# A change to a kernel

A Trainium2 kernel in raw Bass. Each change is traced through the code before it is run; then its result is given, and at the end why.

## The inputs

From the reference program:

~~~python
D_MODEL = 1024
BATCH = 1
SEQ = 512
DEPTH = 2
GRID_W = 64
CTX_LEN = 256
EPS = 1e-6
F_MIN = 1e-6
A_HEAD_DIM = 128
A_HEADS = D_MODEL // (2 * A_HEAD_DIM)
A_WIDTH = A_HEADS * A_HEAD_DIM
HGRN_CHUNK = 64
B_GROUPS = 4
B_WIDTH = D_MODEL - A_WIDTH
B_GROUP_DIM = B_WIDTH // B_GROUPS
B_CHUNK = 128
EV_IN = 5 * A_WIDTH + 2 * B_WIDTH
C_WIDTH = D_MODEL // 4
C_GROUPS = 4
C_GROUP_DIM = C_WIDTH // C_GROUPS
MLA_V_DIM = 128
MLA_HEADS = (D_MODEL - C_WIDTH) // MLA_V_DIM
MLA_NOPE = 128
MLA_ROPE = 64
MLA_QK = MLA_NOPE + MLA_ROPE
Q_LORA = 384
KV_LORA = 256
OD_IN = C_WIDTH + Q_LORA + KV_LORA + MLA_ROPE
ROPE_THETA = 10000.0
ATTN_BLOCK = 128
D_FF = 2816
CONV_W = 3
HEAD_DIM = 64
MIX_WIDTH = D_MODEL
A_HEADS_2 = MIX_WIDTH // 2 // HEAD_DIM
A_PATTERNS = ((128, 1), (512, 4), (2048, 16))
B_HEADS = MIX_WIDTH // 2 // (2 * HEAD_DIM)
C_HEADS = MIX_WIDTH // HEAD_DIM
C_KV_HEADS = C_HEADS // 4
C_HALF_WINDOW = 128
Q_BLOCK = 128
A_WIDTH_2 = A_HEADS_2 * HEAD_DIM
def setup_inputs(seed=0):
    out = dict(first_inputs(seed))
    for name, value in second_inputs(seed + 1).items():
        if name != "x":
            out[name + "_2"] = value
    return out
def setup_inputs(seed=0):
    import zlib
    import numpy as np
    out = dict(_drawn_inputs(seed))
    spreads = {}
    factors = {'ctx': 6.542,
     'norm_mix_w': 7.765,
     'norm_ffn_w': 6.514,
     'ev_onorm_w': 8.0,
     'ev_vnorm_w': 8.0,
     'ev_bs': 3.59,
     'od_qa_norm_w': 8.0,
     'od_w_qb': 2.852,
     'od_kva_norm_w': 8.0,
     'od_q_norm_w': 8.0,
     'od_k_norm_w': 8.0,
     'ffn_conv_b': 8.0,
     'ada_b_2': 4.487,
     'norm_g_2': 5.438,
     'diff_lq1_2': 8.0,
     'diff_lk1_2': 8.0,
     'diff_lq2_2': 8.0,
     'diff_lk2_2': 8.0,
     'diff_subln_g_2': 8.0,
     'c_sink_2': 5.434}
    for name, (base, spread) in spreads.items():
        noise = np.random.default_rng([zlib.crc32(name.encode()), seed]).standard_normal(out[name].shape)
        drawn = base * np.exp(spread * noise) if base else spread * noise
        out[name] = jnp.asarray(drawn.astype(out[name].dtype))
    for name, factor in factors.items():
        out[name] = (out[name] * factor).astype(out[name].dtype)
    return out
~~~

## The kernel

This version passes the check below. Parts that the changes do not touch are left out, as marked.

~~~python
from contextlib import ExitStack
import itertools
import numpy as np
import concourse.bass as bass
from concourse import mybir
F32 = mybir.dt.float32
F32R = mybir.dt.float32r
U32 = mybir.dt.uint32
ALU = mybir.AluOpType
ACT = mybir.ActivationFunctionType
AX = mybir.AxisListType
P = 128
# ... lines 13 to 22 left out
HEADS_M = 6
# ... lines 24 to 32 left out
CONST = dict(ident=P, ones=P, ones64=P, rot=P, masks=2 * (len(LEVELS) + 1) * P, scan=T + 1, pick=12)
VECS = dict(
# ... lines 35 to 46 left out
MODS = [(b, l, 3 * c) for b, n in ((0, 16), (1, 8)) for l in range(2) for c in range(n)]
ADA_COLS = 3 * P
FIRST_MODS = 6
ADA_SLOTS = 4
ADA_BANK = 7
ROUND_MODS = (len(MODS) - FIRST_MODS) // 2
SPLIT = dict(
    win0=(10, D), win1=(10, D), wmlp=(8, D), wout0=(8, D), up0=(2 * FT, D), down0=(FT, D), winM=(8, D), qb=(9, 3 * P), kvb=(6, 4 * P), woutM=(8, D),
    up1=(2 * FT, D), down1=(FT, D), winE=(32, D), woutE=(8, D), winC=(20, D), woutC=(8, D),
)
SPLIT_BEFORE, _n = {}, 0
for _name, (_k, _) in SPLIT.items():
    SPLIT_BEFORE[_name] = _n
    _n += _k
B8 = tuple(range(8))
B5 = tuple(range(5))
V_RUNS = dict(
    win0=((6, 2, 4, 256, 12, 6),), win1=((6, 2, 4, 256, 12, 6),), wmlp=((2, 2, 4, 256, 4, 6), (4, 2, 4, 256, 7, 6)),
    winE=((8, 4, 2, 512, 8, 4), (20, 4, 2, 512, 20, 4)), winC=((10, 2, 4, 256, 10, 4),),
)
LAST_SUM = dict(
    win0=lambda k: 2 * k + 1 if k < 6 else 14 + 2 * (k - 7), win1=lambda k: 2 * k + 1 if k < 6 else 14 + 2 * (k - 7),
    wmlp=lambda k: (1, 3, 6, 6, 9, 9, 11, 13)[k], wout0=lambda k: 2 * k + 1, winM=lambda k: k if k < 5 else 2 * k - 4, qb=lambda k: k, kvb=lambda k: 7 * (k // 2) + (6 if k % 2 else 3),
    woutM=lambda k: k, winE=lambda k: k, woutE=lambda k: 2 * (k - 3) + 1 if k < 6 else k, winC=lambda k: k, woutC=lambda k: k,
)
SUMS = dict(
    adaT=(FIRST_MODS, (4, 5)), n0=(4, (0, 1, 2, 3)), win0=(19, B5), hgS0=(30, B5), hgK0=(13, (5,)), hgU0=(12, (6,)), ro0=(5, (5, 6)),
# ... lines 74 to 80 stand in the diff
    n4=(2, (2, 3)), n4d=(2, (4, 5)), winE=(32, B8), aS=(32, (0, 1, 2, 3)), aT=(32, (4, 5)), aV=(4, (6,)), aL=(4, (7,)),
    bS=(32, (0, 1, 2, 3)), bT=(16, (4, 5)), bV=(4, (6,)), bL=(4, (7,)), nB=(5, (6, 7)), woutE=(8, B8),
    n5=(2, (6, 7)), n5d=(2, (4, 5)), winC=(20, B8), cS=(64, (0, 1, 2, 3)), cT=(64, (4, 5)), cV=(8, (6,)), cL=(8, (7,)), woutC=(8, B8),
    n6=(2, B8),
)
def uses(table, n_rings, ring):
    total, out = [0] * n_rings, {}
    for name, row in table.items():
        n, places = row[0], row[ring]
        out[name] = {b: total[b] for b in places}
        for k in range(n):
            total[places[k % len(places)]] += 1
    return out
BANK_USED = uses(SUMS, 8, 1)
def bank_use(stage, k, loops=0):
    ring = SUMS[stage][1]
    b = ring[k % len(ring)]
    return b, loops + (BANK_USED[stage][b] + k // len(ring))
BANKS_BEFORE = {}
_n = [0] * 8
for _name, (_k, _places) in SUMS.items():
    BANKS_BEFORE[_name] = list(_n)
    for _j in range(_k):
        _n[_places[_j % len(_places)]] += 1
NORM_STAGES = [x for x in SUMS if x in ("n0", "ro0", "ro1", "n1", "n2", "nlat", "nqk", "n3", "n4", "nB", "n5", "n6")]
# ... lines 106 to 112 stand in the diff
U_HALF = S // 2 + 2
U_SIZE = KT * 2 * U_HALF
PAIRS = dict(a=4, b=4, c=8)
PAIRS_BEFORE = dict(a=0, b=4, c=8)
UNITS_BEFORE = dict(a=0, b=16, c=32)
BANDED_ORDER = [8 * a + r + 4 * x for a in range(2) for r in range(4) for x in range(2)]
class Step:
    def __init__(self, eng, sem):
        self.eng, self.sem, self.n = eng, sem, 0
    def mark(self, ins):
        self.n += 1
        ins.then_inc(self.sem, 1)
        return self.n
    def link(self, ins):
        self.eng.wait_ge(self.sem, self.mark(ins))
    def settle(self):
        if self.n:
            self.eng.wait_ge(self.sem, self.n)
def hgrn_steps():
    out = []
    for i in range(3):
        fwd = (4, 5) if i == 0 else (2 * i - 2, 2 * i - 1)
        bwd = (5, 4) if i == 0 else (5 - 2 * i, 4 - 2 * i)
        out += [(0, fwd, i), (1, bwd, i)]
    return out
def two_blocks(nc, dram, out):
    with ExitStack() as ctx:
# ... lines 140 to 173 left out
        LOW_AT = dict(n1=24 * T, n2=15 * T, n3=24 * T, n4=32 * S + 64, n5=32 * S + 64)
        LOW = {at: (parts(f"h_low{at}", ARENA_AT + at, KT, S), parts(f"h_ctx_low{at}", ARENA_AT + at + KT * S, KT, CTX))
               for at in sorted(set(LOW_AT.values()))}
        U_AT = dict(n2=(24 * T, 24 * T + U_SIZE), n3=(16 * S, 16 * S + U_SIZE), n4=(24 * S, 32 * S + 64 + KT * S),
# ... lines 178 to 213 left out
        def carve(*shapes, at=0):
            views = []
            for shape in shapes:
                n = int(np.prod(shape))
                v = arena[:, at:at + n]
                if len(shape) > 1:
                    names = [f"d{i}" for i in range(len(shape))]
                    v = v.rearrange(f"p ({' '.join(names)}) -> p {' '.join(names)}",
                                    **dict(zip(names[1:], shape[1:])))
# ... lines 223 to 236 left out
        bank_full = [sem(f"bank_full{b}") for b in B8]
        bank_free = [sem(f"bank_free{b}") for b in B8]
# ... lines 239 to 266 left out
        def open_bank(eng, stage, k, loops=0):
# ... lines 268 to 273 left out
        def await_sums(eng, stage, k, loops=0):
# ... lines 275 to 277 left out
        def taken(ins, stage, k):
            ins.then_inc(bank_free[bank_use(stage, k)[0]], 1)
        def await_taken(eng, stage, k, loops=0):
            b, used = bank_use(stage, k, loops)
            eng.wait_ge(bank_free[b], used + 1)
        def await_all_taken(eng, stage, n=None):
# ... lines 284 to 286 left out
        def split_use(stage, k, pairs=0):
            n = SPLIT_BEFORE[stage] + k
            return n % 2, pairs + n // 2
        def load_split(eng, stage, k, row, pairs=0):
# ... lines 291 to 315 left out
        def await_spent(eng, stage, k, pairs=None):
# ... lines 317 to 333 left out
        def split_hi(stage, k, pairs=0, spent=None):
# ... lines 335 to 341 left out
            nc.scalar.activation(WH[p][:, 0:L], RAW[p][:, 0:L], ACT.Copy).then_inc(w_hi, 1)
        def split_lo(stage, k, pairs=0):
            p, _ = split_use(stage, k, pairs)
            L = SPLIT[stage][1]
            nc.gpsimd.wait_ge(w_hi, 2 * pairs + (SPLIT_BEFORE[stage] + k + 1))
            for at in range(0, L, L // 2):
                to = slice(at, at + L // 2)
                ins = nc.gpsimd.tensor_tensor(WL[p][:, to], RAW[p][:, to], WH[p][:, to].bitcast(F32), ALU.subtract)
            ins.then_inc(raw_spent[p], 1)
        def await_parts(eng, stage, k, pairs=0):
# ... lines 352 to 386 left out
        def batches(stage):
            return BATCHED[stage] if stage in BATCHED else [(k,) for k in range(len(ITEMS[stage]))]
# ... lines 389 to 392 left out
        def mean_sum(stage, b):
            return ("nqkM", b) if stage == "nqk" else (stage, batches(stage)[b][0] + b)
        def spread_sum(stage, k):
            return (stage, k) if stage == "nqk" else (stage, k + batch_of(stage, k) + 1)
# ... lines 397 to 410 left out
        def square_at(stage, k, j):
            u = square_use(stage, k, j) % NSQ
            return (arena[:, WK_AT + u * S:WK_AT + (u + 1) * S] if stage == "ro0" else SQ[:, u, :])[:, 0:item_width(stage, k)]
# ... lines 414 to 416 left out
        def pool_square(stage, k, j):
            to, x = square_place(nc.gpsimd, stage, k, j), ITEMS[stage][k][0][j]
            nc.gpsimd.tensor_tensor(to, x, x, ALU.mult).then_inc(sq_ready, 1)
# ... lines 420 to 432 left out
        def mean(pe, stage, k, some=None):
            n, srcs, g = item_width(stage, k), ITEMS[stage][k][0], groups(stage, k)
            b = batch_of(stage, k)
            batch = batches(stage)[b]
            ones = C("ones64")[:, 0:P:64] if g == 2 else C("ones")[:, 0:1]
            at = column_at(stage, k)
            tiles_ = [KT - 2, KT - 1] if stage in LAST_APART else [KT - 1] if stage in ADDED else range(1, KT, 2) if (stage, k) in PAIRED else range(len(srcs))
            now = tiles_ if some is None else some
            begins = k == batch[0] and now[0] == tiles_[0]
            bank = open_bank(pe, *mean_sum(stage, b)) if begins else bank_ap(*mean_sum(stage, b))
            for j in now:
                if stage in ADDED and not (stage in LAST_APART and j == KT - 1):
                    await_square_used(pe, square_use(stage, k, j))
                    src = added(stage, k)
                else:
                    if (stage, k) in PAIRED:
                        pe.wait_ge(sq_pair, pair_no(stage, k, j) + 1)
                    else:
                        pe.wait_ge(sq_ready, square_no(stage, k, j) + 1)
                    src = square_at(stage, k, j)
                for t in range(n // P):
                    ins = nc.tensor.matmul(bank[:, at + g * t:at + g * t + g], src[:, t * P:(t + 1) * P], ones,
                                           start=(begins and j == tiles_[0] and t == 0), stop=(j == tiles_[-1]),
                                           skip_group_check=True)
                if k == batch[-1] and j == tiles_[-1]:
                    sums_done(ins, *mean_sum(stage, b))
                elif stage not in ADDED:
                    ins.then_inc(sq_used, 1)
        def batch_columns(stage, b):
            return sum(columns(stage, k) for k in batches(stage)[b])
        def root(stage, b):
            i = batch_no(stage, b)
            if i >= 2:
                x, y = [(x, y) for x in NORM_STAGES for y in range(len(batches(x)))][i - 2]
                await_sums(nc.scalar, *spread_sum(x, batches(x)[y][-1]))
            bank = await_sums(nc.scalar, *mean_sum(stage, b))
            n = batch_columns(stage, b)
            widths = [ITEMS[stage][k][1][1] for k in batches(stage)[b]]
            at = 0
            for width, same in itertools.groupby(batches(stage)[b], lambda k: ITEMS[stage][k][1][1]):
                m = sum(columns(stage, k) for k in same)
                ins = nc.scalar.activation(RS[:, i % 2, at:at + m], bank[:, at:at + m], ACT.Sqrt, bias=small[:, 0:1],
                                           scale=1.0 / width)
                at += m
            assert at == n
            taken(ins, *mean_sum(stage, b))
        def invert(stage, b):
            i, n = batch_no(stage, b), batch_columns(stage, b)
            r, hi, lo = (x[:, i % 2, 0:n] for x in (RS, RH, RL))
            await_taken(nc.vector, *mean_sum(stage, b))
            nc.vector.reciprocal(r, r).then_inc(r_step, 1)
            nc.vector.wait_ge(r_step, 2 * i + 1)
            nc.vector.tensor_copy(hi, r).then_inc(r_step, 1)
            nc.vector.wait_ge(r_step, 2 * i + 2)
            nc.vector.tensor_tensor(lo, r, hi.bitcast(F32), ALU.subtract).then_inc(r_ready, 1)
# ... lines 488 to 502 left out
        def scale_tile(stage, k, j, tick=None):
# ... lines 504 to 527 left out
        def shift_high(stage, k, between=None):
# ... lines 529 to 546 left out
        def scale_parted(stage, k):
            if stage not in ("n0", "n1"):
                invert(stage, k)
# ... lines 550 to 561 left out
        def u_shifts(norm):
            at = dict(n2=mod[:, 1, 0:KT, 0:1], n3=mod[:, 1, 24:24 + KT, 0:1], n4=mod2[:, 0, 0:KT].unsqueeze(2),
# ... lines 564 to 567 left out
        def u_high(norm, tiles_):
            srcs, _, gains = ITEMS[norm][0][0:3]
            for k in tiles_:
                if k == 0:
                    nc.scalar.activation(UNS[norm][0][:, :, 0, S // 2:U_HALF], u_shifts(norm), ACT.Copy).then_inc(u_hi, 1)
# ... lines 573 to 605 left out
        def unscaled_two(pe, norm):
            if (norm, 0) in PAIRED:
                unscaled_sums(pe, norm, 0, [(KT - 1, lambda: mean(pe, norm, 0, range(KT // 2 + 1, KT, 2)))])
                unscaled_sums(pe, norm, 1, [(4, lambda: spread(pe, norm, 0))])
            else:
                unscaled_sums(pe, norm, 0, [(5, lambda: mean(pe, norm, 0))])
# ... lines 612 to 648 left out
        def split_features(pe, stage, c, sums, g, kt, width, src, segs, ready=None, loops=0, pairs=0):
# ... lines 650 to 734 left out
        def part_high(x, s, some=range(KT)):
            for k in some:
                nc.scalar.activation(in_part(x, s, k, 0), H[s][:, k, :], ACT.Copy).then_inc(part_hi, 1)
# ... lines 738 to 816 left out
        def qk_items():
            heads = [(M_QN[:, h, :], C("ones"), P, V("qn", 0)) for h in range(6)]
            heads += [(M_QP[:, j, :], C("ones64"), 64, V("qp", 0)) for j in range(3)]
# ... lines 820 to 833 left out
        DOWN_BEFORE = dict(down0=0, down1=RUN - 1)
# ... lines 835 to 841 left out
        (M_C, M_QL, M_KV, M_PE, M_QN, M_QP, M_KN, M_V, M_P, M_T, M_COS, M_SIN) = carve(
# ... lines 843 to 854 left out
        def m_parts(what, x):
# ... lines 856 to 859 left out
            if what == "q":
                return M_QN[:, x, :], SQR[:, 2 * (x % 2), :], SQR[:, 2 * (x % 2) + 1, :]
            return M_QP[:, x, :], M_TH[x], M_TL[x]
# ... lines 863 to 872 left out
        BIAS_N = dict(a=896, b=896, c=384)
        BIAS_PAIR = dict(a=2 * 896, b=896, c=2 * 384)
# ... lines 875 to 878 left out
        e_sink = sem("e_sink")
        SINKS = small[:, 24:40]
        lam_sem = sem("lam_sem")
        def key_tiles(kind, i):
            return range(4) if kind != "c" else range(max(0, i - 1), min(4, i + 2))
        def earlier(kind, u, lag):
            if u >= lag:
                return kind, u - lag
            return ("a", 4 * PAIRS["a"] + u - lag) if kind == "b" else None
        def turned_sum(kind, u, x):
            return u if kind == "b" else 2 * u + x
        def await_values(eng, kind, u):
            p, i = divmod(u, 4)
            if i == 3:
                await_sums(eng, kind + "V", p)
            else:
                eng.wait_ge(e_val, 3 * (PAIRS_BEFORE[kind] + p) + i + 1)
        def scores_place(kind, u, x):
            return E_SP[:, (2 * (UNITS_BEFORE[kind] + u) + x) % 6, 0:P * len(key_tiles(kind, u % 4))]
        def turned_place(kind, u, x):
            return E_T[:, u % 2, x, 0:len(key_tiles(kind, u % 4)), :]
        def column(tile, kind, u, x):
            p, i = divmod(u, 4)
            return tile[:, (PAIRS_BEFORE[kind] + p) % 2, i, x:x + 1]
        ITEMS = dict(
            n0=modulated(0, 0, (0, 1), "n0"), ro0=readout_items(0), ro1=readout_items(1), n1=modulated(0, 1, (0, 1), "n1"),
            n2=modulated(1, 0, (0, 1), "n2"), nlat=lat_items(), nqk=qk_items(), n3=modulated(1, 1, (0,), "n3"),
# ... lines 906 to 913 stand in the diff
                for k in batch:
                    mean(pe, stage, k)
                for k in before:
                    spread(pe, stage, k)
                before = batch
            for k in before:
                spread(pe, stage, k)
        def roots(stage):
            for b, batch in enumerate(batches(stage)):
                for k in batch:
                    for j in range(len(ITEMS[stage][k][0])):
                        square(stage, k, j)
                if b:
                    root(stage, b - 1)
            root(stage, len(batches(stage)) - 1)
        def scales(stage):
            for b, batch in enumerate(batches(stage)):
                invert(stage, b)
                for k in batch:
                    scale(stage, k)
        block = ctx.enter_context(nc.Block())
        @block.sync
        def _(sp):
            sp.dma_start(vecs[:, :], dram["vecs"]).then_inc(const_in, 16)
            sp.dma_start(const[:, :], dram["const"]).then_inc(const_in, 16)
            sp.dma_start(XL, dram["xl"]).then_inc(x_in, 16)
            sp.dma_start(XC, dram["xc"]).then_inc(x_in, 16)
# ... lines 941 to 985 left out
            for stage, (n, _) in SPLIT.items():
                if stage in ("win0", "win1", "wmlp"):
                    continue
# ... lines 989 to 1001 left out
                if stage == "winM":
                    await_all_taken(sp, "down0")
                    await_sums(sp, "winM", 1)
# ... lines 1005 to 1023 left out
        def _(pe):
# ... lines 1025 to 1054 left out
            for g in range(FIRST_MODS):
# ... lines 1056 to 1058 left out
                for k in range(2):
                    if g == 3:
                        mean(pe, "n0", k)
# ... lines 1062 to 1164 left out
            def ffn(l, segs, norm, after):
# ... lines 1166 to 1180 left out
                for x in range(2):
# ... lines 1182 to 1208 left out
                    if x:
                        mean(pe, after, 0, range(1, KT // 2, 2))
# ... lines 1211 to 1234 left out
            project_both()
            means(pe, "n1")
            ffn(0, (0, 1), "n1", "n2")
            unscaled_two(pe, "n2")
            g = 2
            for c in range(2, 8):
                for s in range(2 if c >= 5 else 1):
                    g = split_features(pe, "winM", c, "winM", g, KT, P, h_parts("n2"), (s,),
                                       ready=h_there(pe, "n2") if c in (2, 5) else None)
                    if c == 6 and s == 0:
                        mean(pe, "nlat", 0, (2,))
                    if c == 7:
                        mean(pe, "nlat", 1 + s)
                if c in (2, 3):
                    mean(pe, "n2", 1, range(KT // 2 * (c - 2), KT // 2 * (c - 1)))
                if c == 4:
                    spread(pe, "n2", 1)
                if c == 5:
                    mean(pe, "nlat", 0, (0, 1))
                if c == 6:
                    spread(pe, "nlat", 0)
            for c in range(9):
                split_features(pe, "qb", c, "qb", c, 3, P, lambda s, k: (QLH[:, k, :], QLL[:, k, :]), (0,),
                               ready=(lambda s, k: pe.wait_ge(lat_lo, k + 1)) if c == 0 else None)
                if c == 0:
                    for k in range(3, 5):
                        mean(pe, "nlat", k)
# ... lines 1262 to 1267 stand in the diff
            sums_done(nc.tensor.matmul(bank[:, :], C("rot"), M_PE[:, 0, 0:S], start=True, stop=True), "ropek", 0)
            for h in range(6):
                wh, wl = await_parts(pe, "kvb", h)
                MM = nc.tensor.matmul
                if h % 2 == 0:
                    for j in range(2):
                        for s, (_, n) in enumerate(SEGS):
                            bank = open_bank(pe, "kvb", key_sum(h + j, s))[:, 0:n]
                            for k in range(2):
                                hi, lo = seg_of(KVH, k, s), seg_of(KVL, k, s)
                                cols = slice((2 * k + j) * P, (2 * k + j + 1) * P)
                                MM(bank, wh[:, cols], hi, start=(k == 0), stop=False)
                                MM(bank, wh[:, cols], lo, start=False, stop=False)
                                ins = MM(bank, wl[:, cols], hi, start=False, stop=(k == 1))
                            sums_done(ins, "kvb", key_sum(h + j, s))
                else:
                    for t in range(6):
                        g = 7 * (h // 2) + 4 + t // 2
                        bank = bank_ap("kvb", g) if t % 2 else open_bank(pe, "kvb", g)
                        to = bank[:, t % 2 * 2 * P:(t % 2 + 1) * 2 * P]
                        for k in range(2):
                            hi, lo = (x[:, k, t * P:(t + 1) * P] for x in (KVH, KVL))
                            cols = slice(2 * k * P, 2 * (k + 1) * P)
                            MM(to, hi, wh[:, cols], start=(k == 0), stop=False)
                            MM(to, lo, wh[:, cols], start=False, stop=False)
                            ins = MM(to, hi, wl[:, cols], start=False, stop=(k == 1))
                        if t % 2:
                            sums_done(ins, "kvb", g)
                for k in QK_MEANS[h]:
                    mean(pe, "nqk", k)
                for k in QK_SPREADS[h]:
                    spread(pe, "nqk", k)
            for k in QK_MEANS[6]:
                mean(pe, "nqk", k)
# ... lines 1302 to 1307 left out
            for k in QK_SPREADS[6]:
                spread(pe, "nqk", k)
            for j in range(3):
                bank = open_bank(pe, "ropeq", j)
                await_taken(pe, *spread_sum("nqk", 6 + j))
                sums_done(nc.tensor.matmul(bank[:, :], C("rot"), M_QP[:, j, :], start=True, stop=True), "ropeq", j)
# ... lines 1314 to 1322 left out
            await_all_taken(pe, "nqk")
# ... lines 1324 to 1326 left out
            units = [(h, i) for h in range(HEADS_M) for i in range(4)]
# ... lines 1328 to 1391 left out
            def attention(kind):
                n = 4 * PAIRS[kind]
                Q, K, VT = dict(a=(E_QA, E_KA, E_VA), b=(E_QB, E_KB, E_VB), c=(C_Q, C_K, C_V))[kind]
# ... lines 1395 to 1478 left out
            for h in range(4):
                mean(pe, "nB", h)
            half_sums(1)
            for h in range(4):
                spread(pe, "nB", h)
# ... lines 1484 to 1499 left out
        def _(act):
# ... lines 1501 to 1509 left out
            def mod_row(g):
                act.wait_ge(ada_sums, g + 1)
                A(ADA_ROW[:, row_place(g), :], ps[:, ADA_BANK, 0:ADA_COLS], ACT.Copy).then_inc(ada_row, 1)
# ... lines 1513 to 1519 left out
            for k in range(2):
                root("n0", k)
# ... lines 1522 to 1527 left out
            def y_high(y, to, n):
                for k in range(KT):
                    A(to[:, k, :], y[:, k, 0:n], ACT.Copy).then_inc(y_hi, 1)
            def hgrn(r):
# ... lines 1532 to 1555 left out
                def turned_keys(n):
# ... lines 1557 to 1561 left out
                    taken(A(KD[:, n % 2, :, :, :].rearrange("p h c n -> p (h c n)"), bank[:, :], ACT.Copy), SK, keys_sum(n))
# ... lines 1563 to 1620 left out
                root(f"ro{r}", 0)
# ... lines 1622 to 1640 left out
            for k in range(KT // 2):
                A(y_part(k, 0), Y[:, k, :], ACT.Copy).then_inc(y_hi, 1)
# ... lines 1643 to 1654 left out
            def ffn(l, segs, after):
# ... lines 1656 to 1658 left out
                def gate_pair(c, i, ahead_=True):
# ... lines 1660 to 1664 left out
                    if c and isinstance(i, int) and i == FT // 2 - 1:
                        A(hidden_parts(l, 0, 0)[0], inner_pair(0, width), ACT.Copy).then_inc(g_hi, 1)
# ... lines 1667 to 1677 left out
                for x in range(2):
                    def g_high(c, i=0):
                        A(hidden_parts(l, x, c)[0], inner_pair(c, width, i), ACT.Copy).then_inc(g_hi, 1)
# ... lines 1681 to 1697 left out
            for k in range(KT // 2, KT):
                act.wait_ge(y_ready, k - KT // 2 + 1)
                A(y_part(k, 0), Y[:, k, :], ACT.Copy).then_inc(y_hi, 1)
            def out_squares(stage, norm, after, segs):
# ... lines 1702 to 1712 left out
                for s in range(segs):
                    root(norm, s)
            def down_squares(norm):
                stage, down = DEFERRED[norm], dict(n2="down0", n4="down1")[norm]
# ... lines 1717 to 1723 left out
                root(norm, 0)
# ... lines 1725 to 1731 left out
            ffn(0, (0, 1), "n2")
            down_squares("n2")
            deferred_shift("n2")
            for j in range(NSQ):
                await_taken(act, "down0", down_sum("down0", j, 1))
                square("n2", 1, j)
# ... lines 1738 to 1741 left out
            for g, to in enumerate(dst):
                if first_sum.get(g, 0) >= 2:
                    ahead("winM", first_sum[g])
                if g >= 2:
                    bank = await_sums(act, "winM", g)
                    taken(A(to, bank[:, 0:to.shape[-1]], ACT.Copy), "winM", g)
                if g == 2:
                    for j in range(NSQ, KT):
                        await_taken(act, "down0", down_sum("down0", j, 1))
                        square("n2", 1, j)
                if g == 3:
                    root("n2", 1)
                if g == 4:
                    shift_high("n2", 1)
                for k, j in LAT_SQUARES.get(g, ()):
                    await_taken(act, "winM", g)
                    square("nlat", k, j)
                if g == 7:
                    root("nlat", 0)
                if g == 8:
                    for k in range(3):
                        if k < 2:
                            act.wait_ge(lat_scaled, k + 1)
                        else:
                            await_taken(act, *spread_sum("nlat", 0))
                        A(QLH[:, k, :], M_QL[:, k, :], ACT.Copy).then_inc(lat_hi, 1)
                    split_hi("qb", 0)
            split_hi("qb", 1)
            root("nlat", 1)
            for g in range(9):
                if g == 4:
# ... lines 1773 to 1793 stand in the diff
            split_hi("woutM", 0)
            split_hi("woutM", 1)
            def part_keys(first, last):
                for what, x in M_PARTED[first:last]:
                    if what == "r":
                        act.wait_ge(m_rope, 1)
                        await_taken(act, *spread_sum("nlat", 4))
                    elif what == "t":
                        act.wait_ge(m_rope, 2 + x)
                    else:
                        if x >= 2:
                            await_sums(act, "mS", 4 * x - 5)
                        await_taken(act, *spread_sum("nqk", 10 + 2 * x if what == "k" else x))
                    whole, high, _ = m_parts(what, x)
                    A(high, whole, ACT.Copy).then_inc(qk_hi, 1)
            part_keys(0, 4)
            for u in range(26):
                if u == 1:
                    part_keys(4, 7)
                if u in (4, 8, 12, 16):
                    part_keys(*((7, 9), (9, 12), (12, 14), (14, 16))[u // 4 - 1])
                if u < 24:
                    h, i = divmod(u, 4)
                    act.wait_ge(m_max, u + 1)
                    if u >= 3:
                        await_sums(act, "mT", u - 3)
                    if i == 0 and h >= 2:
                        act.wait_ge(m_inv, h - 1)
# ... lines 1822 to 1825 left out
                if u >= 2:
# ... lines 1827 to 1834 left out
                    taken(A(M_T[:, w % 3, :, :], ps[:, 4:6, :].rearrange("p b n -> p (b n)")[:, 0:T]
                            .rearrange("p (t n) -> p t n", t=6), ACT.Copy), "mT", w)
# ... lines 1837 to 1846 left out
            for g in range(2, 32):
# ... lines 1848 to 1851 left out
                elif dst[g]:
                    bank = await_sums(act, "winE", g)
                    taken(A(dst[g][0], bank[:, :], ACT.Copy, scale=dst[g][1]), "winE", g)
            split_hi("woutE", 0)
            split_hi("woutE", 1)
            def attention(kind):
                n = 4 * PAIRS[kind]
                for u in range(n + 2):
# ... lines 1860 to 1873 left out
                    if kind == "b" and 6 <= u < 10:
                        if u == 6:
                            await_taken(act, "aL", 3)
                        A(YH[:, u - 6, :], HL[:, u - 6, :], ACT.Copy).then_inc(y_hi, 1)
                    if u >= 2:
# ... lines 1879 to 1883 left out
                        taken(A(to, bank[:, 0:to.shape[1] * P].rearrange("p (t n) -> p t n", n=P), ACT.Copy),
# ... lines 1885 to 1889 left out
            root("nB", 0)
            split_hi("woutE", 3)
            for k in range(KT // 2, KT):
                act.wait_ge(y_ready, k + 1)
                A(YH[:, k, :], HL[:, k, :], ACT.Copy).then_inc(y_hi, 1)
# ... lines 1895 to 1900 left out
            root("n5", 0)
            deferred_shift("n5")
            for g in range(2, 20):
                ahead("winC", g)
                if g in (10, 11):
                    continue
                bank = await_sums(act, "winC", g)
                if g < 10:
                    to, scale = (C_Q[:, g, :], 0.125) if g < 8 else (C_K[:, g - 8, :], 1.0)
                    taken(A(to, bank[:, :], ACT.Copy, scale=scale), "winC", g)
# ... lines 1911 to 1919 left out
        def _(pool):
            TT = nc.gpsimd.tensor_tensor
            def differences(r, n, between=None):
# ... lines 1923 to 1943 left out
                if between:
                    split_lo(*between)
# ... lines 1946 to 1956 left out
            for c in range(2):
                split_lo("win0", c)
            for s in range(2):
                odd_lows("n0", s)
            for r in range(2):
                win, following = f"win{r}", "wmlp" if r else "win1"
                for c in range(4 if r else 2, 8):
                    split_lo(win, c)
                differences(r, 0, (win, 8))
                split_lo(win, 9)
                for n in range(1, 6):
                    differences(r, n)
                for c in range(2):
                    split_lo(following, c)
                part_low(r + 1)
                for c in range(2, 4):
                    split_lo(following, c)
            pool.wait_ge(hg_round, 2)
            for name, to in (("vnw", VNW), ("bsb", BSB), ("wst", WST)):
                pool.dma_start(to, dram[name]).then_inc(mlp_tab, 16)
            for c in range(4, 8):
                split_lo("wmlp", c)
            parted = dict(up0="n1", winM="n2", up1="n3", winE="n4", winC="n5")
            for stage, (n, _) in SPLIT.items():
                if stage in ("win0", "win1", "wmlp"):
                    continue
                first = 0
                if stage in parted:
                    first = 1
                    for k in range(2):
                        split_lo(stage, k)
                        if (parted[stage], 0) in PAIRED:
                            add_pairs(parted[stage], 0, (KT // 2 + 1 + 2 * k,))
                    if parted[stage] in DEFERRED:
                        first = 2
                        for k in range(2):
                            split_lo(stage, 2 + k)
                            for j in range(4 * k + 1, 4 * k + 4, 2):
                                odd_low(parted[stage], 0, j)
                    else:
                        odd_lows(parted[stage], 0)
                    if stage == "winM":
                        first = 3
                        for k in range(4, 6):
# ... lines 2001 to 2012 stand in the diff
                        split_lo(stage, c)
                    for k in range(11, 21):
                        await_taken(pool, "kvb", key_sum(*divmod(k - 9, 2)))
                        pool_square("nqk", k, 0)
                    for x in range(len(M_PARTED)):
                        whole, high, low_ = m_parts(*M_PARTED[x])
                        pool.wait_ge(qk_hi, x + 1)
                        TT(low_, whole, high.bitcast(F32), ALU.subtract).then_inc(qk_lo, 1)
                    continue
                if stage[:4] == "down":
                    for x in range(2):
                        for c in range(2):
                            split_lo(stage, RUN * x + c)
                        if x:
                            add_pairs("n2" if stage == "down0" else "n4", 0, range(1, KT // 2, 2))
                        with pool.Fori(0, RUN // 2 - 1) as i:
                            for c in range(2, 4):
                                split_lo(stage, RUN * x + c, i)
                        split_lo(stage, RUN * x + RUN - 1)
                    continue
                if stage == "woutE":
                    first = 1
                    for k in range(2):
                        split_lo(stage, k)
                    for k in range(KT // 2):
                        pool.wait_ge(y_hi, 16 + k + 1)
                        TT(YLo[:, k, :], HL[:, k, :], YH[:, k, :].bitcast(F32), ALU.subtract).then_inc(y_first, 1)
                    for h in range(4):
                        await_taken(pool, "bL", h)
                        pool_square("nB", h, 0)
                with pool.Fori(first, n // 2) as i:
                    for k in range(2):
                        split_lo(stage, k, i)
                if n % 2:
                    split_lo(stage, n - 1)
        @block.vector
        def _(dve):
# ... lines 2050 to 2088 left out
            for k in range(2):
                invert("n0", k)
# ... lines 2091 to 2351 left out
            for s in range(2):
                invert("n1", s)
            for s in range(2):
                scale_parted("n1", s)
            ffn(0, (0, 1), "n2")
            scale_parted("n2", 0)
            for c in range(2):
                scaled_sums(step, "n2", c, M_C[:, c, :], 1.0)
            scale_parted("n2", 1)
            invert("nlat", 0)
            for k in range(3):
                scale_tile("nlat", 0, k, lat_scaled if k < 2 else None)
            for k in range(3):
                dve.wait_ge(lat_hi, k + 1)
                ins = TT(QLL[:, k, :], M_QL[:, k, :], QLH[:, k, :].bitcast(F32), ALU.subtract)
                ins.then_inc(lat_lo, 1)
            invert("nlat", 1)
            for k in range(1, 5):
                scale("nlat", k)
            def rotate(stage, g, x, before):
                bank = await_sums(dve, stage, g)
                dve.wait_ge(m_tab, 32)
                if before:
                    dve.wait_ge(m_rope, before)
                taken(TT(M_TMP, bank[:, :], M_SIN, ALU.mult), stage, g)
                step.link(TT(x, x, M_COS, ALU.mult))
                await_taken(dve, stage, g)
                TT(x, x, M_TMP, ALU.add).then_inc(m_rope, 1)
            dve.wait_ge(lat_hi, 4)
            TT(KVL, M_KV, KVH.bitcast(F32), ALU.subtract).then_inc(lat_lo, 1)
            await_taken(dve, *spread_sum("nlat", 3))
            rotate("ropek", 0, M_PE[:, 0, 0:S], 0)
            for h in range(6):
                for x in range(3 if h % 2 else 0):
                    g = 7 * (h // 2) + 4 + x
# ... lines 2387 to 2397 stand in the diff
                rotate("ropeq", j, M_QP[:, j, :], j + 1)
            for c in range(2):
                bank = await_sums(dve, "fb", c)
                taken(nc.vector.tensor_copy(YM[:, c, :], bank[:, :]), "fb", c)
            def m_bound(u):
                h, i = divmod(u, 4)
                await_sums(dve, "mS", u)
                b = bank_use("mS", u)[0]
                nm = NM[:, h % 2, i, 0:1]
                step.link(nc.vector.tensor_reduce(nm, ps[:, b:b + 2, :].rearrange("p b n -> p (b n)")[:, 0:T],
                                                  AX.X, ALU.max))
                TS(nm, nm, -float(192 ** -0.5), None, ALU.mult).then_inc(m_max, 1)
            def m_inverse(h):
                dve.wait_ge(m_exp, 4 * h + 4)
                nc.vector.reciprocal(LINV[:, h % 2, :, 0], LSUM[:, h % 2, :, 0]).then_inc(m_inv, 1)
            def m_out(h):
                bank = await_sums(dve, "mV", h)
                taken(nc.vector.tensor_copy(YM[:, 2 + h, :], bank[:, :]), "mV", h)
                inv = await_sums(dve, "mL", h)
                await_taken(dve, "mV", h)
                taken(TT(YM[:, 2 + h, :], YM[:, 2 + h, :], inv[:, :], ALU.mult), "mL", h)
            for u in range(24 + 4):
                if u >= 7 and u % 4 == 3:
                    m_out((u - 7) // 4)
                if u < 24:
                    m_bound(u)
                    dve.wait_ge(m_exp, u + 1)
# ... lines 2425 to 2518 left out
            invert("nB", 0)
            for h in range(4):
                scale("nB", h)
                await_taken(dve, *spread_sum("nB", h))
# ... lines 2523 to 2539 left out
            invert("n6", 0)
            for j in range(KT):
                scale_tile("n6", 0, j, y_out)
def shape_tables():
# ... lines 2544 to 2578 left out
    cc = np.concatenate([np.kron(eye2, np.cos(a64)), -np.kron(eye2, np.sin(a64))], 1) / np.sqrt(S * 64.0)
    dft = np.concatenate([np.cos(a512).reshape(4, P, S), np.sin(a512).reshape(4, P, S)], 0).transpose(1, 0, 2)
# ... lines 2581 to 2592 left out
    return {k: np.ascontiguousarray(v, dtype=f) for k, v in dict(
        const=const, cos=np.cos(ang), sin=np.sin(ang), cc=cc, dft=dft, bias_a=bias_a, bias_b=bias_b,
        bias_c=bias_c).items()}
def chunks_of(w, columns):
    k = w.shape[0] // P
    w = w.reshape(k, P, w.shape[1])
    return np.stack([np.ascontiguousarray(w[:, :, c].transpose(1, 0, 2)).reshape(P, -1) for c in columns])
def laid_out(a):
    r = np.arange
    narrow = [r(c * P, (c + 1) * P) for c in range(64)]
    def col(v):
        v = np.asarray(v)
        return v.reshape(-1, P).T
    out = dict(shape_tables())
    for l in range(2):
        w = a["ffn_w_up"][l]
        out[f"up{l}"] = chunks_of(w, [x + r(j * P, (j + 1) * P) for j in range(FT) for x in (0, FF)])
        down = a["ffn_w_down"][l].reshape(FT, P, D)
        out[f"down{l}"] = down.reshape(FT // 2, 2, P, 2, S).transpose(3, 0, 2, 1, 4).reshape(FT, P, D)
    ada = [a["ada_w"], a["ada_w_2"]]
    out["ada"] = np.stack([ada[b][l].reshape(2, 4, P, -1)[half, :, :, P * k:P * k + ADA_COLS].transpose(1, 0, 2)
                           for b, l, k in MODS for half in range(2)])
    w = a["ev_w_in"][0]
    def value_chunks(w, at, n, per, width):
        return w[:, at:at + width].reshape(n, per, P, width).transpose(0, 2, 1, 3).reshape(n, P, -1)
    for h in range(2):
        tiles = chunks_of(w, [x + 256 * h + r(P) for at in (1024, 1536, 0, 2048) for x in (at, at + P)])
        out[f"win{h}"] = np.concatenate([tiles[:6], value_chunks(w, 512 + 256 * h, 2, 4, 256), tiles[6:]])
    tiles = chunks_of(w, [2560 + P * k + r(P) for k in range(4)])
# ... lines 2622 to 2629 stand in the diff
    def in_runs(chunks, w, runs):
        for first, n, per, width, _, _ in runs:
            chunks[first:first + n] = value_chunks(w, P * first, n, per, width)
        return chunks
    out["winE"] = in_runs(chunks_of(a["ab_w_in_2"][0], narrow[:32]), a["ab_w_in_2"][0], V_RUNS["winE"])
    w = a["ab_w_out_2"][0]
    in_halves = [chunks_of(w[x * S:(x + 1) * S], [P * (2 * c + m) + r(P) for m in range(2)]) for x in range(2) for c in range(3)]
    out["woutE"] = np.concatenate([np.concatenate(list(two), 1)[None] for two in in_halves] + [chunks_of(w, narrow[6:8])])
    heads = np.concatenate([h * 64 + r(64) for h in BANDED_ORDER])
    out["winC"] = chunks_of(a["c_w_in_2"][0], [heads[P * c:P * c + P] for c in range(8)]
                            + [1024 + P * c + r(P) for c in range(4)] + [1536 + heads[P * c:P * c + P] for c in range(8)])
    out["winC"] = in_runs(out["winC"], a["c_w_in_2"][0], V_RUNS["winC"])
    out["woutC"] = chunks_of(a["c_w_out_2"][0][heads], narrow[:8])
    vecs = dict(c=col(a["c"]), cc=col(a["c_ctx"]), c2=col(a["c_2"]), lb=col(a["ev_lb_logits"]),
                onorm=col(a["ev_onorm_w"]), qa=col(a["od_qa_norm_w"]), kva=col(a["od_kva_norm_w"]),
                subln=col(a["diff_subln_g_2"]), fg=col(a["final_g_2"]))
    for l in range(2):
        vecs[f"ab{l}"], vecs[f"ab{2 + l}"] = col(a["ada_b"][l]), col(a["ada_b_2"][l])
        vecs[f"nm{l}"], vecs[f"nf{l}"] = col(a["norm_mix_w"][l]), col(a["norm_ffn_w"][l])
        vecs[f"ng{l}"] = col(a["norm_g_2"][l])
        vecs[f"cw{l}"], vecs[f"cb{l}"] = col(a["ffn_conv_w"][l]), col(a["ffn_conv_b"][l])
    for x, w in (("q", a["od_q_norm_w"][0]), ("k", a["od_k_norm_w"][0])):
        vecs[x + "n"] = col(w[:P])
        vecs[x + "p"] = col(np.concatenate([w[P:], w[P:]]))
    lam = np.concatenate([a[f"diff_{x}_2"][0] for x in ("lq1", "lk1", "lq2", "lk2")])
    vecs["lam"] = np.broadcast_to(lam[None], (P, 256))
    vecs["sink"] = np.broadcast_to(a["c_sink_2"][0][BANDED_ORDER][None], (P, 16))
    out["vecs"] = np.concatenate([vecs[name] for name in VECS], 1)
# ... lines 2658 to 2674 left out
~~~

## The check

Each version is built for the chip and then run in the instruction-level simulator with its race detector on. The run must end, and the outputs must be finite and agree with the reference within bounds. A version can fail by a data race, a semaphore race, a deadlock, NaN or inf, wrong values, a read of memory that it has not written, or a refusal by the build. The simulator fills memory that was never written with NaN and refuses most reads of bytes that still belong to an earlier tile. The race detector takes semaphore waits and drains, with what follows from them, as order. Queue order serves between TensorE's matmuls and transposes, except in the row-tile case below; on another engine it does not order a compute instruction's write after an earlier compute instruction's read, whatever the distance. It also counts as data races, when nothing orders them, two engines on one PSUM bank and 32-partition quadrant, reads included; two matmuls from different row tiles of one tiling mode into one bank and quadrant; and two Pool instructions in which different Q7 cores both read or both write the same 16 partitions, the cores being counted from each operand's start partition. A wait on an engine's compute instruction covers its earlier compute instructions. Most reads of SBUF or PSUM bytes last written under another tensor's name are refused, padding included.

## Change 1, to the kernel above

~~~diff
--- before.py
+++ after.py
@@ -74,7 +74,7 @@
     win1=(19, B5), hgS1=(30, B5), hgK1=(13, (5,)), hgU1=(12, (6,)), ro1=(5, (5, 6)),
     wmlp=(14, B5), sv=(8, B8), wout0=(16, B8),
     n1=(4, B8), up0=(88, B8), down0=(12, B8),
-    n2=(4, (5, 6)), n2d=(2, (7, 4)), winM=(11, B5), nlat=(7, (5, 6, 7)), qb=(9, B8), ropek=(1, (7,)), kvb=(21, B5), nqkM=(2, (5,)), nqk=(21, (6, 7)),
+    n2=(4, (5, 6)), n2d=(2, (7, 4)), winM=(11, B5), nlat=(7, (5, 6, 7)), qb=(9, B8), ropek=(1, (7,)), kvb=(21, B5), nqkM=(3, (5,)), nqk=(21, (6, 7)),
     fa=(4, (0, 1, 2, 3)), ropeq=(3, (0, 1, 2)), fb=(2, (3, 4)),
     mS=(24, (0, 2)), mT=(24, (4,)), mV=(6, (6,)), mL=(6, (7,)), woutM=(8, B8),
     n3=(2, (6, 7)), n3d=(2, (4, 5)), up1=(44, (0, 1, 2, 3)), down1=(8, B8),
@@ -106,7 +106,7 @@
 ADDED = ("n0", "n1", "n3", "n5", "n6")
 LAST_APART = ADDED[1:]
 PAIRED = (("n2", 0), ("n4", 0))
-BATCHED = dict(ro0=(range(4),), ro1=(range(4),), nlat=(range(1), range(1, 5)), nqk=(range(9), range(9, 21)), nB=(range(4),))
+BATCHED = dict(ro0=(range(4),), ro1=(range(4),), nlat=(range(1), range(1, 5)), nqk=(range(9), range(9, 15), range(15, 21)), nB=(range(4),))
 RS_COLS = 48
 PARTED = dict(n0=0, n1=2, n2=4, n3=6, n4=7, n5=8)
 DEFERRED = dict(n2="winM", n3="up1", n4="winE", n5="winC")
@@ -906,8 +906,8 @@
             n4=modulated2(0, "n4"), nB=subln_items(), n5=modulated2(1, "n5"), n6=final_items(),
         )
         assert all(len(ITEMS[x]) + len(batches(x)) == SUMS[x][0] for x in NORM_STAGES if x != "nqk")
-        QK_MEANS = (range(0, 3), range(3, 6), range(6, 9), range(9, 11), range(11, 15), range(15, 19), range(19, 21))
-        QK_SPREADS = ((), (), (), range(0, 3), range(3, 6), range(6, 9), range(9, 21))
+        QK_MEANS = (range(6, 9), (), (), range(9, 11), range(11, 15), range(15, 19), range(19, 21))
+        QK_SPREADS = ((), (), (), range(0, 3), range(3, 6), range(6, 15), range(15, 21))
         def means(pe, stage):
             before = ()
             for batch in batches(stage):
@@ -1262,6 +1262,8 @@
                 if c == 2:
                     for k in range(1, 5):
                         spread(pe, "nlat", k)
+                if c >= 3:
+                    mean(pe, "nqk", c - 3)
             bank = open_bank(pe, "ropek", 0)
             pe.wait_ge(m_tab, 32)
             pe.wait_ge(lat_lo, 4)
@@ -1773,21 +1775,20 @@
                     for s in range(2):
                         await_taken(act, *spread_sum("nlat", 1 + s))
                     A(KVH, M_KV, ACT.Copy).then_inc(lat_hi, 1)
-                c, m = g // 3, g % 3
                 ahead("qb", g)
                 bank = await_sums(act, "qb", g)
-                taken(A(M_QN[:, 2 * c + m, :] if m < 2 else M_QP[:, c, :], bank[:, :], ACT.Copy), "qb", g)
+                taken(A(M_QN[:, g, :] if g < 6 else M_QP[:, g - 6, :], bank[:, :], ACT.Copy), "qb", g)
             split_hi("kvb", 0)
             split_hi("kvb", 1)
             for h in range(6):
-                if h == 3:
-                    root("nqk", 0)
+                if h in (3, 5):
+                    root("nqk", h // 2 - 1)
                 ahead("kvb", h)
                 for x in () if h % 2 else (h, h + 1):
                     for s in range(2):
                         bank = await_sums(act, "kvb", key_sum(x, s))
                         taken(A(seg_of(M_KN, x, s), bank[:, 0:SEGS[s][1]], ACT.Copy), "kvb", key_sum(x, s))
-            root("nqk", 1)
+            root("nqk", 2)
             for t in range(4):
                 bank = await_sums(act, "fa", t)
                 taken(A(M_AB[:, t, :, :].rearrange("p c n -> p (c n)"), bank[:, :], ACT.Copy), "fa", t)
@@ -2001,12 +2002,19 @@
                             split_lo(stage, k)
                     if len(ITEMS[parted[stage]]) == 2:
                         odd_lows(parted[stage], 1)
+                if stage == "qb":
+                    for c in range(9):
+                        split_lo(stage, c)
+                        if c >= 2:
+                            await_taken(pool, "qb", c - 2)
+                            pool_square("nqk", c - 2, 0)
+                    continue
                 if stage == "kvb":
                     for c in range(2):
                         split_lo(stage, c)
                     await_all_taken(pool, "qb")
                     for c in range(2, 6):
-                        for k in QK_MEANS[c - 2]:
+                        for k in QK_MEANS[c - 2][c == 2:]:
                             if k >= 9:
                                 await_taken(pool, "kvb", key_sum(*divmod(k - 9, 2)))
                             pool_square("nqk", k, 0)
@@ -2387,11 +2395,11 @@
                     bank = await_sums(dve, "kvb", g)
                     taken(nc.vector.tensor_copy(M_V[:, 2 * x:2 * x + 2, h - 1:h + 1, :],
                                                 bank.rearrange("p (t h n) -> p t h n", t=2, h=2)), "kvb", g)
-                if h == 3:
-                    invert("nqk", 0)
+                if h in (3, 5):
+                    invert("nqk", h // 2 - 1)
                 for k in QK_SPREADS[h]:
                     scale("nqk", k)
-            invert("nqk", 1)
+            invert("nqk", 2)
             for k in QK_SPREADS[6]:
                 scale("nqk", k)
             for j in range(3):
@@ -2622,8 +2630,8 @@
     out["wmlp"] = np.concatenate([tiles[:2], value_chunks(w, 3072, 2, 4, 256), value_chunks(w, 3328, 2, 4, 256), tiles[2:]])
     out["wout0"] = chunks_of(a["ev_w_out"][0], narrow[:8])
     out["winM"] = chunks_of(a["od_w_in"][0], narrow[:7] + [np.concatenate([896 + r(64), 896 + r(64)])])
-    out["qb"] = chunks_of(a["od_w_qb"][0], [x for c in range(3) for x in (
-        384 * c + r(128), 384 * c + 192 + r(128), np.concatenate([384 * c + 128 + r(64), 384 * c + 320 + r(64)]))])
+    out["qb"] = chunks_of(a["od_w_qb"][0], [192 * h + r(128) for h in range(HEADS_M)] + [
+        np.concatenate([384 * c + 128 + r(64), 384 * c + 320 + r(64)]) for c in range(3)])
     out["kvb"] = chunks_of(a["od_w_kvb"][0], [
         np.concatenate([256 * h + P * x + r(P) for h in (h0, h0 + 1)]) for h0 in range(0, HEADS_M, 2) for x in range(2)])
     out["woutM"] = chunks_of(a["od_w_out"][0], narrow[:8])
~~~

### Trace

1. Hunks, in diff order.
 - `SUMS`: `nqkM=(2, (5,))` becomes `(3, (5,))`. Bank 5 gains one use; every later count on bank 5 shifts by one.
 - `BATCHED`: `nqk` goes from two batches to three: 0–8, 9–14, 15–20.
 - `QK_MEANS` / `QK_SPREADS`: means 0–5 leave the kvb loop and h=0 gets 6–8; spreads 9–14 move to h=5.
 - PE qb loop: new `mean(pe, "nqk", c - 3)` for c=3..8. Touches bank 5, `sq_ready`, `sq_used`.
 - ScalarE: the qb copy destination is reindexed (`M_QN[:, g, :]` for g<6, else `M_QP[:, g - 6, :]`); roots move to h=3, h=5 and after the loop.
 - Pool: a new qb branch interleaves `split_lo` with squares 0–6; the kvb branch squares `QK_MEANS[0][1:]`, that is 7 and 8.
 - VectorE: inverts at h=3, h=5 and after the loop.
 - Host `qb` layout: six nope chunks, then three rope chunks.

2. Host layout against the copies. The new chunk g<6 takes columns `192 * h + r(128)`, the nope part of head h, and it lands in `M_QN[:, g, :]`. Chunk 6+c joins columns 384c+128.. and 384c+320.., the rope parts of heads 2c and 2c+1, and lands in `M_QP[:, c, :]`. The old code put nope heads 2c and 2c+1 and the same rope pair in the same places. `qk_items` lists six `M_QN` heads, then three `M_QP`, so item k now equals sum g=k for k=0..8. The chunk width stays 3·128 = 384 per partition, and there are still 9 chunks. This closes.

3. Squares on Pool. At c=2 it runs `split_lo("qb", 2)`, then `await_taken(pool, "qb", 0)`, then square 0. At c=8 it makes square 6. The kvb branch then does `await_all_taken(pool, "qb")` and `QK_MEANS[0][1:]` = 7, 8 at c=2. At c=3 and c=4 the lists are empty; at c=5 they are 9, 10; after that range(11, 21). Squares run 0..20 once each, in order. Does square k read its own copy? `await_taken("qb", k)` covers the ScalarE copy of sum k, which writes item k. This closes. The bodies of `square_place` and `square_no` are left out.

4. Means on PE run 0..5 (c=3..8), 6–8 (h=0), 9–10 (h=3), 11–14 (h=4), 15–18 (h=5), 19–20 after the loop: again in order and once each. Spreads run 0–2, 3–5, 6–14, 15–20, also complete.

5. Roots and batches. Batch 0 ends at mean 8 (h=0) and its root is at h=3. Batch 1 ends at mean 14 (h=4) and its root is at h=5. Batch 2 ends at mean 20, root after the loop. `root` for batch 2 waits on the last spread of batch 0, which is spread 8, issued by PE at h=5. Mean 15 at h=5 opens `nqkM` 2 and needs root 1, which `root` reaches after the sum of mean 14; the spread it also requires belongs to nlat's second batch, issued at qb c=2. No cycle here.

6. Bank order, since means now open a bank in the middle of qb. For k=0 in `mean`: `b` = 0, `batch` = range(9), `tiles_` = range(1), so `begins` is true (`k == batch[0] and now[0] == tiles_[0]`), and `bank = open_bank(pe, *mean_sum(stage, b))` runs with `("nqkM", 0)`. The ring is `(5,)`, so this is bank 5.

7. Which uses of bank 5 does the table place ahead of it? `uses` walks `SUMS` in dict order: `nlat`, `qb`, `ropek`, `kvb`, `nqkM`. Let X be the bank-5 count before `nlat`.
 - `nlat=(7, (5, 6, 7))`: k=0, 3, 6 fall on bank 5, so their counts are X, X+1, X+2.
 - `qb=(9, B8)`: k=5 falls on bank 5 (`ring[5 % 8]`), with count X+3.
 - `ropek` uses bank 7 and `kvb` uses banks 0–4: nothing on bank 5.
 - `nqkM` k=0: count X+4.
 Turn X+4 on bank 5 therefore follows qb sum 5.

8. When does PE issue each? In the loop `for c in range(9)`, `split_features(pe, "qb", c, "qb", c, ...)` produces sum c. After c=3 the added line `if c >= 3: mean(pe, "nqk", c - 3)` calls mean 0. At that point PE has issued qb sums 0, 1, 2, 3, on banks 0–3. Sums 4 and 5 come in the next two trips of the same queue.

9. What does opening wait for? The body of `open_bank` (268–273) is left out. The printed protocol fixes its count: `taken` adds one to `bank_free[b]`, and `await_taken` for use number `used` waits for `used + 1`. The number of earlier uses that must have been released is thus `used` = X+4, and the wait to open is `bank_free[5] >= X+4`. Can bank_free[5] reach X+4 earlier? Every release on the bank belongs to one use. Through the last nlat use there are X+3 releases. The only remaining release ahead is ScalarE's `taken(A(M_QN[:, g, :] ...), "qb", g)` at g=5.

10. Can g=5 be released? ScalarE runs `bank = await_sums(act, "qb", g)` for g=5, which needs PE's sum 5. PE issues that only after mean 0, at c=5. PE is held in its own stream, and no other engine can write a matmul sum. The cycle is: PE open of bank 5 for `nqkM` 0 → ScalarE release of qb 5 → PE qb sum 5 → the same PE open.

11. Was the old order safe? Formerly the first nqk mean ran at kvb h=0, after all nine qb sums had been issued, so qb 5 could be taken. The nlat spreads inside the qb loop are also safe: they end at c=2, while qb 5 and its neighbours on banks 6 and 7 come later, matching the table. Only the new call inverts the table order. A hidden open that skipped the wait would contradict these counts, since the two uses of bank 5 would then be numbered against their issue order.

12. Could the fault be met earlier as something else? Before c=3, square 0 needs Pool's `await_taken("qb", 0)`, and Pool's `split_lo("qb", 2)` needs ScalarE's high half; neither needs PE beyond sum 2. ScalarE copies g=0..3 normally, then waits on qb 4. Pool makes at most squares 0–3 and stops on qb 4's release. VectorE waits on later sums. Everything stops behind PE, with no write left that would make wrong values first.

13. Weighing. The layout, squares, batch indices and roots close. The single fault is certain on every schedule: mean 0 opens bank 5 at c=3, ahead of qb sum 5, which the bank table places before it on the same bank. PE waits for a release that only its own later matmuls can cause. The forecast is a deadlock in the qb loop after chunk 3.

Verdict before the run: it deadlocks (chance of passing: 4 in 100).

### Result

The version deadlocked.

~~~text
DeadlockException: Deadlock detected!
simulate(): machine quiescent with 9 timeline(s) still parked — deadlock:
  Core 0: ACT waits for PE, PE waits for ACT.
  The program has branches, so an instruction said to be still to come may never run.
  Core 0: ACT is stuck at I-12497 (Activation, kernel.py:342): bank_full4 (Sem104) is 41 and must be >= 42. PE I-5741 (Matmult, kernel.py:661) would add 1, but comes 14 instructions after I-5726, where PE is stuck; 98 more instructions would add to it.
  Core 0: PE is stuck at I-5726 (EventSemaphore, just before kernel.py:454): bank_free5 (Sem113) is 55 and must be >= 56. ACT I-12504 (Activation, kernel.py:1780) would add 1, but comes 4 instructions after I-12497, where ACT is stuck; 72 more instructions would add to it.
  Core 0: SP is stuck at I-432 (DMACopy, kernel.py:295): raw_spent0 (Sem163) is 58 and must be >= 59. PL I-14471 (TensorTensor, kernel.py:349) would add 1, but comes 1 instruction after I-14470, where PL is stuck; 22 more instructions would add to it.
  Core 0: DVE is stuck at I-16294 (EventSemaphore, just before kernel.py:2384): bank_full7 (Sem107) is 18 and must be >= 20. PE I-5789 (Matmult, kernel.py:661) would add 1, but comes 56 instructions after I-5726, where PE is stuck; 47 more instructions would add to it.
  Core 0: PL is stuck at I-14470 (TensorTens
~~~

## Trying a fix

Steps 7 to 10 found this fault. PE I-5726, stuck just before line 454, is the opening for `nqkM` 0: `bank_free5` is 55 and needs 56. ACT I-12504 at line 1780 would add it with the copy of `qb` 5. ACT I-12497 waits for `bank_full4` 42 from PE. The printed message is cut.

~~~diff
--- before.py
+++ after.py
@@ -75,5 +75,5 @@
     wmlp=(14, B5), sv=(8, B8), wout0=(16, B8),
     n1=(4, B8), up0=(88, B8), down0=(12, B8),
-    n2=(4, (5, 6)), n2d=(2, (7, 4)), winM=(11, B5), nlat=(7, (5, 6, 7)), qb=(9, B8), ropek=(1, (7,)), kvb=(21, B5), nqkM=(3, (5,)), nqk=(21, (6, 7)),
+    n2=(4, (5, 6)), n2d=(2, (7, 4)), winM=(11, B5), nlat=(7, (5, 6, 7)), qb=(9, B5), ropek=(1, (7,)), kvb=(21, B5), nqkM=(3, (5,)), nqk=(21, (6, 7)),
     fa=(4, (0, 1, 2, 3)), ropeq=(3, (0, 1, 2)), fb=(2, (3, 4)),
     mS=(24, (0, 2)), mT=(24, (4,)), mV=(6, (6,)), mL=(6, (7,)), woutM=(8, B8),
~~~

With `qb` on banks 0 to 4, the last use of bank 5 before `nqkM` 0 is `nlat` 6, the spread of item 4 issued at c=2 and released by VectorE without any later `qb` sum. `winM`, `qb` and `kvb` keep their issue order on banks 0 to 4. Sum 5 now reuses bank 0 and needs the copy of sum 0, which ScalarE can make. The left-out square slots and the new third batch remain the risk; they look general. Chance of passing: 83 in 100.

The patched version passed the check.

The run confirms that with `qb` on banks 0 to 4 the cycle is gone and the rest of the change passes; it was not run on a chip. The patch cures the fault and keeps the early means and three batches. On its bank, sum c of `qb` now waits for the release of sum c-5, where with eight banks it was c-8. The square slots, a guess at left-out lines, were not tested alone. No second place needs mending.

## Why change 1 failed

The rule is in `uses`: a bank's turns are numbered in the order of `SUMS`, so PE has to open them in that order. A turn opened early waits for releases that its own queue has yet to make possible. Before the change, every `qb` sum was issued ahead of the first `nqk` mean, which kept the two orders alike.

A chip would hang too (not run): the Trainium skill's architecture page says the engines synchronise only through semaphores, and its page on debugging hangs names unsatisfiable waits as a cause.

The trace in hindsight. Steps 7 to 10 decided it, and they hold. One detail is false. Step 12: Pool "stops on qb 4's release". It stops earlier, in `split_lo("qb", 6)`: I-14471, one instruction after the stuck I-14470, would add the 59th `raw_spent0`. With 110 chunks before `qb`, 55 of them even, `qb` chunks 0, 2 and 4 give 58, so chunk 6 is the 59th. Step 9 inferred the left-out `open_bank` body; the stuck wait on `bank_free5` agrees with its count. The layout, square and root checks in steps 2 to 5 are supported by the patched version, which keeps those lines.

To carry over. When a change moves work that opens a PSUM bank to another place in the PE stream, list the bank's turns in the table's order and compare them with the new issue order, including turns of the stage it is now interleaved with.
